# A change to a kernel

A Trainium2 kernel in Tile. Each change is traced through the code before it is run; then its result is given, and at the end why.

## The inputs

From the reference program:

~~~python
D_MODEL = 1024
BATCH = 1
SEQ = 256
DEPTH = 2
MLSTM_HEADS = 4
MLSTM_HEAD_DIM = D_MODEL // MLSTM_HEADS
MLSTM_WIDTH = MLSTM_HEADS * MLSTM_HEAD_DIM
MLSTM_CHUNK = 64
QK_CONV_WIDTH = 4
CONV_WIDTH = D_MODEL
SHORT_CONV_K = 3
D_FF = 3584
N_EXPERTS = 8
TOP_K = 2
N_DENSE = (DEPTH + 1) // 2
N_MOE = DEPTH // 2
ALPHA = (2 * DEPTH) ** 0.25
BETA = (8 * DEPTH) ** -0.25
LN_EPS = 1e-5
SPLIT_SIZES = (2 * MLSTM_WIDTH, MLSTM_WIDTH, MLSTM_WIDTH, MLSTM_HEADS, MLSTM_HEADS,
               CONV_WIDTH, CONV_WIDTH, CONV_WIDTH, D_MODEL, D_MODEL)
PROJ_WIDTH = sum(SPLIT_SIZES)
kernel_name = 'hybrid_mlstm_shortconv_moe_deepnorm'
_drawn_inputs = setup_inputs
def setup_inputs(seed: int = 0) -> dict:
    key = jax.random.key(seed)
    ks = jax.random.split(key, 20)
    f32 = jnp.float32
    nrm = lambda k, shape, scale: jax.random.normal(k, shape, f32) * scale
    D, H, W, Wc = D_MODEL, MLSTM_HEADS, MLSTM_WIDTH, CONV_WIDTH
    b_gates = jnp.concatenate(
        [nrm(ks[5], (DEPTH, H), 0.1),
         jnp.linspace(3.0, 6.0, H, dtype=f32)[None, :] + nrm(ks[6], (DEPTH, H), 0.1)], axis=-1)
    return {
        'x': nrm(ks[0], (BATCH, SEQ, D), 1.0),
        'c': nrm(ks[1], (BATCH, D), 1.0),
        'w_ada': nrm(ks[2], (DEPTH, D, 6 * D), 0.5 * D ** -0.5),
        'b_ada': nrm(ks[3], (DEPTH, 6 * D), 0.02),
        'w_in': nrm(ks[4], (DEPTH, D, PROJ_WIDTH), D ** -0.5),
        'b_gates': b_gates,
        'conv_qk': nrm(ks[7], (DEPTH, QK_CONV_WIDTH, 2 * W), QK_CONV_WIDTH ** -0.5),
        'hn_gain': 1.0 + nrm(ks[8], (DEPTH, W), 0.05),
        'conv_short': nrm(ks[9], (DEPTH, SHORT_CONV_K, Wc), SHORT_CONV_K ** -0.5),
        'w_out': nrm(ks[10], (DEPTH, D, D), BETA * D ** -0.5),
        'ln_g': 1.0 + nrm(ks[11], (DEPTH, 2, D), 0.05),
        'ln_b': nrm(ks[12], (DEPTH, 2, D), 0.02),
        'dense_w13': nrm(ks[13], (N_DENSE, D, 2 * D_FF), D ** -0.5),
        'dense_w2': nrm(ks[14], (N_DENSE, D_FF, D), BETA * D_FF ** -0.5),
        'w_router': nrm(ks[15], (N_MOE, D, N_EXPERTS), D ** -0.5),
        'moe_w13': nrm(ks[16], (N_MOE, N_EXPERTS, D, 2 * D_FF), D ** -0.5),
        'moe_w2': nrm(ks[17], (N_MOE, N_EXPERTS, D_FF, D), BETA * D_FF ** -0.5),
    }
def setup_inputs(seed=0):
    import zlib
    import numpy as np
    out = dict(_drawn_inputs(seed))
    spreads = {}
    factors = {'hn_gain': 3.098}
    for name, (base, spread) in spreads.items():
        noise = np.random.default_rng([zlib.crc32(name.encode()), seed]).standard_normal(out[name].shape)
        drawn = base * np.exp(spread * noise) if base else spread * noise
        out[name] = __import__('jax').numpy.asarray(drawn.astype(out[name].dtype))
    for name, factor in factors.items():
        out[name] = (out[name] * factor).astype(out[name].dtype)
    return out
~~~

## The kernel

This version passes the check below. Parts that the changes do not touch are left out, as marked.

~~~python
from contextlib import ExitStack
import concourse.bass as bass
import concourse.tile as tile
from concourse import mybir
from concourse._compat import with_exitstack
from concourse.masks import make_identity
F32 = mybir.dt.float32
F32R = mybir.dt.float32r
BF = mybir.dt.bfloat16
I32 = mybir.dt.int32
AF = mybir.ActivationFunctionType
OP = mybir.AluOpType
AX = mybir.AxisListType
D = 1024
S = 256
H = 4
DH = 256
FF = 3584
NE = 8
KC = D // 128
STEPS = FF // 512
ALPHA = 4.0 ** 0.25
EPS = 1e-5
OFF = 1000.0
NRAW = 5
C_QK, C_V, C_O, C_IG, C_FG = 0, 2048, 3072, 4096, 4100
C_CB, C_CC, C_CX, C_GA, C_GB = 4104, 5128, 6152, 7176, 8200
SH_A, SC_A, G_A, SH_F, SC_F, G_F = range(6)
@with_exitstack
def trunk(ctx: ExitStack, tc: tile.TileContext, x, c, w_ada, b_ada, w_in, b_gates, conv_qk,
          hn_gain, conv_short, w_out, ln_g, ln_b, dense_w13, dense_w2, w_router, moe_w13,
          moe_w2, out):
    nc = tc.nc
    V, A, T, G = nc.vector, nc.scalar, nc.tensor, nc.gpsimd
    const = ctx.enter_context(tc.tile_pool(name="const", bufs=1))
    wts = ctx.enter_context(tc.tile_pool(name="wts", bufs=3))
    big = ctx.enter_context(tc.tile_pool(name="big", bufs=6))
    half = ctx.enter_context(tc.tile_pool(name="half", bufs=5))
    rows = ctx.enter_context(tc.tile_pool(name="rows", bufs=1))
    small = ctx.enter_context(tc.tile_pool(name="small", bufs=2))
    psum = ctx.enter_context(tc.tile_pool(name="psum", bufs=8, space=bass.MemoryType.PSUM))
    def bank(shape=(128, 512), name="bank"):
        return psum.tile(list(shape), F32, tag="bank", name=name)
    def t8(name, dt=F32):
        return big.tile([128, KC, S], dt, tag="t8", name=name)
    def tok8(name, dt=F32):
        return big.tile([128, 2, D], dt, tag="t8", name=name)
    def h4(name, dt=F32, shape=(128, 4, S)):
        return half.tile(list(shape), dt, tag="h4", name=name)
    def bcast(src, n):
        return bass.AP(tensor=src.tensor, offset=src.offset, ap=[[0, 128], [1, n]])
    def split(hi, lo, src):
        A.copy(hi, src)
        V.tensor_tensor(lo, src, hi.bitcast(F32), op=OP.subtract)
    def unit(src):
        a = src.shape[1]
        raw = wts.tile([128, a, 2048 // a], F32, tag="raw", bufs=NRAW, name="raw")
        nc.sync.dma_start(raw, src)
        hi = wts.tile([128, a, 2048 // a], F32R, tag="hi", bufs=3, name="whi")
        lo = wts.tile([128, a, 2048 // a], F32R, tag="lo", bufs=3, name="wlo")
        split(hi, lo, raw)
        return hi, lo
    def kview(w):
        return w.rearrange("(c p) n -> p c n", p=128)
    ident = const.tile([128, 128], F32, name="ident")
    make_identity(nc, ident)
    ones = const.tile([128, 128], F32, name="ones")
    V.memset(ones, 1.0)
    neghalf = const.tile([128, 1], F32, name="neghalf")
    V.memset(neghalf, -0.5)
    cT = const.tile([128, 8], F32, name="cT")
    nc.scalar.dma_start(cT, c[0].rearrange("(p j) -> p j", j=8))
    cond = const.tile([128, 8], F32, name="cond")
    A.activation(cond, cT, AF.Silu)
    z = tok8("z_in")
    nc.scalar.dma_start(z, x[0].rearrange("(t p) d -> p t d", p=128))
    prm = []
    for l in range(2):
        r = small.tile([128, 128], F32, tag="prow", bufs=1, name="prow")
# ... lines 80 to 82 left out
        nc.scalar.dma_start(r[96:128], (ln_g, ln_b)[l].rearrange("l i (c p) -> (l i c) p", p=128))
        pt = bank()
        T.transpose(pt[:, 0:128], r, ident)
        t = const.tile([128, 128], F32, name=f"prm{l}")
        A.copy(t, pt[:, 0:128])
        prm.append(t)
    r = small.tile([128, 128], F32, tag="prow", bufs=1, name="prow")
    nc.scalar.dma_start(r[0:96], b_ada.rearrange("l (s p) -> (l s) p", p=128))
    pt = bank()
    T.transpose(pt[:, 0:96], r[0:96], ident[0:96, 0:96])
    badaT = const.tile([128, 96], F32, name="badaT")
    A.copy(badaT, pt[:, 0:96])
    bg = const.tile([64, 2], F32, name="bg")
    V.memset(bg, 0.0)
# ... lines 97 to 99 left out
    def lng_col(l, i):
        b = 96 + l * 16 + i * 8
        return prm[0][:, b:b + 8], prm[1][:, b:b + 8]
    sel = const.tile([4, H, 128], F32, name="sel")
    V.memset(sel, 1.0)
    G.affine_select(sel, sel, pattern=[[-1, H], [0, 128]], compare_op=OP.is_equal, fill=0.0,
                    base=0, channel_multiplier=1)
    wada = [w_ada[l].rearrange("(p j) n -> p j n", j=8) for l in range(2)]
    def ada_acc(l, s, hf):
        acc = small.tile([128, 512], F32, tag="acc", name="acc")
        c0 = s * D + hf * 512
        for jh in range(2):
            raw = wts.tile([128, 4, 512], F32, tag="raw", bufs=NRAW, name="raw")
            nc.sync.dma_start(raw, wada[l][:, jh * 4:jh * 4 + 4, c0:c0 + 512])
            for jj in range(4):
                j = jh * 4 + jj
                if j == 0:
                    V.tensor_scalar(acc, raw[:, jj], cond[:, j:j + 1], None, op0=OP.mult)
                else:
                    V.scalar_tensor_tensor(acc, raw[:, jj], cond[:, j:j + 1], acc, op0=OP.mult, op1=OP.add)
        return acc
    def ada_col(l, s, dst, plus, hf):
        acc = ada_acc(l, s, hf)
        pt = bank((128, 4, 128))
        for cc in range(4):
            T.matmul(pt[:, cc, :], acc[:, cc * 128:cc * 128 + 128], ones, start=True, stop=True)
        b0 = l * 48 + s * 8 + hf * 4
        V.scalar_tensor_tensor(dst[:, hf * 4:hf * 4 + 4], pt[:, :, 0], plus, badaT[:, b0:b0 + 4],
                               op0=OP.add, op1=OP.add)
    def ada_row(l, s, dst, hf):
        c0 = s * D + hf * 512
        d = dst[:, hf * 512:hf * 512 + 512]
        nc.scalar.dma_start(d, bcast(b_ada[l, c0:c0 + 512], 512))
        acc = ada_acc(l, s, hf)
        pt = bank()
        T.matmul(pt, ones, acc, start=True, stop=True)
        V.scalar_tensor_tensor(d, pt, 1.0, d, op0=OP.add, op1=OP.add)
    tasks = []
    def background(n=1):
        for _ in range(n):
            if tasks:
                tasks.pop(0)()
    def col_tasks(l, s, plus):
        dst = small.tile([128, 8], F32, tag="adac", bufs=4, name="adac")
        tasks.extend([lambda hf=hf: ada_col(l, s, dst, plus, hf) for hf in range(2)])
        return dst
    def row_tasks(l, s):
        dst = rows.tile([128, D], F32, tag="g1", bufs=2, name="g1")
        tasks.extend([lambda hf=hf: ada_row(l, s, dst, hf) for hf in range(2)])
        return dst
    def rsqrt_eps(dst, var):
        t = small.tile([128, 1], F32, tag="ve", bufs=4, name="ve")
        V.tensor_scalar(t, var, EPS, None, op0=OP.add)
        G.tensor_tensor(dst, t, neghalf, op=OP.pow)
    def standard(z, r, tb):
        st = small.tile([128, 2, 6], F32, tag="st", name="st")
        for hf in range(2):
            V.bn_stats(st[:, hf, :], r[:, hf])
        mv = small.tile([128, 2], F32, tag="mv", name="mv")
        V.bn_aggr(mv, st)
        rstd = small.tile([128, 1], F32, tag="rstd", name="rstd")
        rsqrt_eps(rstd, mv[:, 1:2])
        V.tensor_scalar(z[:, tb, :], r.rearrange("p a b -> p (a b)"), mv[:, 0:1], rstd,
                        op0=OP.subtract, op1=OP.mult)
    def norm(tb, y, xA, g1, z):
        r = h4("r", F32, (128, 2, 512))
        for hf in range(2):
            s = slice(hf * 512, hf * 512 + 512)
            V.tensor_tensor(r[:, hf], y[hf], g1[:, s], op=OP.mult)
            V.tensor_tensor(r[:, hf], r[:, hf], xA[:, tb, s], op=OP.add)
        standard(z, r, tb)
    def ln_rows(l, i):
        g = h4("lng", F32, (128, D))
        b = h4("lnb", F32, (128, D))
        nc.scalar.dma_start(g, bcast(ln_g[l, i], D))
        nc.scalar.dma_start(b, bcast(ln_b[l, i], D))
        return g, b
    def residual(z, l, i):
        g, b = ln_rows(l, i)
        xA = tok8("xA")
        for tb in range(2):
            V.scalar_tensor_tensor(xA[:, tb], z[:, tb], ALPHA, g, op0=OP.mult, op1=OP.mult)
            V.scalar_tensor_tensor(xA[:, tb], b, ALPHA, xA[:, tb], op0=OP.mult, op1=OP.add)
        return xA
    def fold(l, i, sc1, sh):
        g, b = lng_col(l, i)
        Gc = small.tile([128, 8], F32, tag="Gc", name="Gc")
        Bc = small.tile([128, 8], F32, tag="Bc", name="Bc")
        V.tensor_tensor(Gc, g, sc1, op=OP.mult)
        V.tensor_tensor(Bc, b, sc1, op=OP.mult)
        V.tensor_tensor(Bc, Bc, sh, op=OP.add)
        return Gc, Bc
    def affine_parts(hi, lo, src, g, b):
        n = src.shape[-1]
        A.activation(hi, src, AF.Identity, bias=b, scale=g)
        t = small.tile([128, 256], F32, tag="hf", bufs=3, name="hf")
        V.tensor_scalar(t[:, 0:n], src, g, b, op0=OP.mult, op1=OP.add)
        V.tensor_tensor(lo, t[:, 0:n], hi.bitcast(F32), op=OP.subtract)
    def make_h(z, Gc, Bc):
        hi, lo = t8("h_hi", F32R), t8("h_lo", F32R)
        for tb in range(2):
# ... lines 201 to 209 left out
        return hi, lo
    def group(w, c0, hi, lo):
        out_ = [bank((128, 2, S), name="grp") for _ in range(2)]
        for kh in range(2):
# ... lines 214 to 224 left out
        return out_
    def passes(o, ahi, alo, whi, wlo, start, stop):
        T.matmul(o, ahi, whi, start=start, stop=False)
        T.matmul(o, alo, whi, start=False, stop=False)
        T.matmul(o, ahi, wlo, start=False, stop=stop)
    def proj_units(y, units, k0, ahi, alo, start, stop, order):
        for tb in order:
            ts = slice(tb * 128, tb * 128 + 128)
            for ui, (whi, wlo) in enumerate(units):
                for kk in range(2):
                    k = k0 + 2 * ui + kk
                    for hf in range(2):
                        hs = slice(hf * 512, hf * 512 + 512)
                        passes(y[tb][hf], ahi[:, k, ts], alo[:, k, ts], whi[:, kk, hs], wlo[:, kk, hs],
                               start and ui == 0 and kk == 0, stop and ui == len(units) - 1 and kk == 1)
    def gates(mix, l, win, hi, lo):
        gst_hi = wts.tile([128, KC, 128], F32R, tag="hi", bufs=3, name="gst_hi")
        gst_lo = wts.tile([128, KC, 128], F32R, tag="lo", bufs=3, name="gst_lo")
        G.memset(gst_hi.bitcast(F32), 0.0)
        G.memset(gst_lo.bitcast(F32), 0.0)
        grow = mix.tile([36, S], F32, name="grow")
        G.memset(grow, 0.0)
        gr = mix.tile([128, KC, 8], F32, name="graw")
        nc.scalar.dma_start(gr, win[:, :, C_IG:C_IG + 8])
        for src, dst in ((slice(4, 8), slice(0, 4)), (slice(0, 4), slice(32, 36))):
            A.copy(gst_hi[:, :, dst], gr[:, :, src])
            V.tensor_tensor(gst_lo[:, :, dst], gr[:, :, src], gst_hi[:, :, dst].bitcast(F32), op=OP.subtract)
        pg = bank()
        for k in range(KC):
            T.matmul(pg[:, 0:S], gst_hi[:, k], hi[:, k], start=k == 0, stop=False)
            T.matmul(pg[:, 0:S], gst_hi[:, k], lo[:, k], start=False, stop=False)
            T.matmul(pg[:, 0:S], gst_lo[:, k], hi[:, k], start=False, stop=k == KC - 1)
        f, e, bb, r, M = (mix.tile([4, S], F32, name=n) for n in ("gf", "ge", "gb", "gr", "gM"))
        V.tensor_scalar(f, pg[0:4, 0:S], bg[0:4, l:l + 1], None, op0=OP.add)
        A.activation(r, pg[32:36, 0:S], AF.Identity, bias=bg[32:36, l:l + 1])
        V.scalar_tensor_tensor(e, f, -1.0, f, op0=OP.mult, op1=OP.min)
        A.activation(e, e, AF.Exp)
        A.activation(e, e, AF.Ln, bias=1.0)
        V.scalar_tensor_tensor(f, f, 0.0, e, op0=OP.min, op1=OP.subtract)
        V.tensor_tensor_scan(bb, ones[0:4, 0:1].to_broadcast([4, S]), f, 0.0, op0=OP.mult, op1=OP.add)
        V.tensor_tensor(r, r, bb, op=OP.subtract)
        V.tensor_tensor_scan(M, r, r, 0.0, op0=OP.max, op1=OP.max)
        V.tensor_tensor(e, bb, M, op=OP.add)
        V.tensor_copy(grow[0:4], r)
        A.activation(grow[32:36], e, AF.Exp, scale=-1.0)
        pc = bank((128, 2, 36))
        for tb in range(2):
            T.transpose(pc[:, tb], grow[:, tb * 128:tb * 128 + 128], ident[0:36, 0:36])
        gcol = mix.tile([128, 2, 36], F32, name="gcol")
        V.tensor_copy(gcol, pc)
        return M, gcol
    def qk_conv(mix, cpads, l, gi, banks, dst):
        for b in range(2):
            cp = cpads[(gi * 2 + b) % 2]
            A.copy(cp[:, :, 3:3 + S], banks[b])
            for m in range(2):
                ch = gi * 4 + b * 2 + m
                w = [prm[l][:, t * 16 + ch:t * 16 + ch + 1] for t in range(4)]
                t = mix.tile([128, S], F32, tag="cv", bufs=2, name="cv")
                V.tensor_scalar(t, cp[:, m, 0:S], w[0], None, op0=OP.mult)
                for j in range(1, 4):
                    V.scalar_tensor_tensor(t, cp[:, m, j:j + S], w[j], t, op0=OP.mult, op1=OP.add)
                A.activation(dst[:, ch % 8, :], t, AF.Silu)
    def head(mix, v_ext, h, q, k, M, gcol, hmT):
        pM = bank()
        T.matmul(pM[:, 0:S], sel[:, h], M, start=True, stop=True)
        W = mix.tile([128, 384], F32, tag="W", bufs=2, name="W")
        V.tensor_scalar(W[:, 0:256], pM[:, 0:S], gcol[:, 0, h:h + 1], 0.0, op0=OP.subtract, op1=OP.max)
        V.tensor_scalar(W[:, 256:384], pM[:, 128:S], gcol[:, 1, h:h + 1], 0.0, op0=OP.subtract, op1=OP.max)
        A.activation(W, W, AF.Exp, scale=-1.0)
# ... lines 295 to 302 left out
        P = mix.tile([128, 384], F32, tag="P", bufs=2, name="P")
        V.scalar_tensor_tensor(P, ps[:, 0:384], DH ** -0.5, W, op0=OP.mult, op1=OP.mult)
        pt = bank((128, 2, S))
        for tb in range(2):
# ... lines 307 to 313 left out
            d = mix.tile([128, 2], F32, tag="den", bufs=2, name="den")
# ... lines 315 to 318 left out
            hm = mix.tile([128, DH], F32, tag="hm", bufs=2, name="hm")
            A.activation(hm, pn[:, 0:DH], AF.Copy, scale=d[:, 0:1])
            st = mix.tile([128, 6], F32, tag="hst", bufs=2, name="hst")
            V.bn_stats(st, hm)
            mv = mix.tile([128, 2], F32, tag="hmv", bufs=2, name="hmv")
            V.bn_aggr(mv, st)
            rstd = mix.tile([128, 1], F32, tag="hrs", bufs=2, name="hrs")
# ... lines 326 to 331 left out
    def mixer(ctx, l, z, Gc, Bc, xA, g1):
        mix = ctx.enter_context(tc.tile_pool(name=f"mix{l}", bufs=1))
        cpads = [mix.tile([128, 2, S + 3], F32, name=f"cpad{i}") for i in range(2)]
        upads = [mix.tile([128, 2, S + 2], F32, name=f"upad{i}") for i in range(1)]
# ... lines 336 to 339 left out
        v_ext = mix.tile([128, 2, H, DH + 1], F32, name="v_ext")
        G.memset(v_ext[:, :, :, DH:DH + 1], 1.0)
        win = kview(w_in[l])
        hi, lo = make_h(z, Gc, Bc)
# ... lines 344 to 428 left out
        for tb in range(2):
            norm(tb, y[tb], xA, g1, z_out)
        return z_out
    def ffn(w13, w2, z, Gc, Bc, l, g1):
        a13, a2 = kview(w13), kview(w2)
        hi, lo = make_h(z, Gc, Bc)
        xA = residual(z, l, 0)
        y = [[bank() for _ in range(2)] for _ in range(2)]
        prev = None
        def down(j, ghi, glo):
            if j < STEPS - 1:
                for u in range(2):
                    f0 = j * 4 + 2 * u
                    proj_units(y, [unit(a2[:, f0:f0 + 2, :])], 2 * u, ghi, glo, j == 0 and u == 0, False, (0, 1))
            else:
                units = [unit(a2[:, j * 4 + 2 * u:j * 4 + 2 * u + 2, :]) for u in range(2)]
                proj_units(y, units, 0, ghi, glo, False, True, (0, 1))
# ... lines 446 to 464 left out
        for tb in range(2):
# ... lines 466 to 468 left out
    def moe(ctx, z, Gc, Bc, l, g1):
        const = ctx.enter_context(tc.tile_pool(name="mconst", bufs=1))
        small = ctx.enter_context(tc.tile_pool(name="msmall", bufs=2))
        xgs = ctx.enter_context(tc.tile_pool(name="xgs", bufs=1))
        wr = const.tile([128, KC, NE], F32, name="wr")
        nc.scalar.dma_start(wr, kview(w_router[0]))
        iota8 = const.tile([128, 2, NE], F32, name="iota8")
        G.iota(iota8, pattern=[[0, 2], [1, NE]], base=0, channel_multiplier=0, allow_small_or_imprecise_dtypes=True)
        slots = [const.tile([128, 128], F32, name=f"slots{i}") for i in range(2)]
        for i in range(2):
            G.iota(slots[i], pattern=[[1, 128]], base=128 * i - int(OFF), channel_multiplier=0,
                   allow_small_or_imprecise_dtypes=True)
        before = const.tile([128, 128], BF, name="before")
        V.memset(before, 1.0)
        G.affine_select(before, before, pattern=[[1, 128]], compare_op=OP.is_gt, fill=0.0, base=0,
                        channel_multiplier=-1)
        ones_b = const.tile([128, 128], BF, name="ones_b")
        V.memset(ones_b, 1.0)
        hf = t8("hf")
        for tb in range(2):
            for q in range(2):
# ... lines 490 to 498 left out
        for tb in range(2):
# ... lines 500 to 503 left out
        lgT = small.tile([NE, S], F32, tag="lgT", bufs=1, name="lgT")
        A.copy(lgT, pl[0:NE, 0:S])
        pt = bank((128, 2, NE))
        for tb in range(2):
            T.transpose(pt[:, tb], lgT[:, tb * 128:tb * 128 + 128], ident[0:NE, 0:NE])
        def r8(name, n=NE, dt=F32):
            return const.tile([128, 2, n], dt, name=name)
# ... lines 511 to 513 left out
        for i in range(2):
            V.tensor_reduce(m[i], lg, axis=AX.X, op=OP.max)
            V.tensor_tensor(eq, lg, m[i].to_broadcast([128, 2, NE]), op=OP.is_equal)
            V.scalar_tensor_tensor(eq, eq, -float(NE), iota8, op0=OP.mult, op1=OP.add)
            V.tensor_reduce(ix, eq, axis=AX.X, op=OP.min)
            V.tensor_tensor(oh[i], eq, ix.to_broadcast([128, 2, NE]), op=OP.is_equal)
            if i == 0:
                V.scalar_tensor_tensor(lg, oh[0], -3.0e38, lg, op0=OP.mult, op1=OP.add)
        mask = r8("mask", dt=BF)
        V.tensor_tensor(mask, oh[0], oh[1], op=OP.add)
        pp = bank((128, 3, NE))
        for o, parts in ((0, ((before, 0),)), (1, ((ones_b, 0), (before, 1))), (2, ((ones_b, 0), (ones_b, 1)))):
            for i, (w, tb) in enumerate(parts):
                T.matmul(pp[:, o], w, mask[:, tb], start=i == 0, stop=i == len(parts) - 1)
        pos = r8("pos")
        V.scalar_tensor_tensor(pos, mask, -OFF, pp[:, 0:2], op0=OP.mult, op1=OP.add)
        most = const.tile([128, 1], F32, name="most")
        V.tensor_reduce(most, pp[:, 2], axis=AX.X, op=OP.max)
        most_i = const.tile([128, 1], I32, name="most_i")
        V.tensor_copy(most_i, most)
        V.tensor_tensor(e2, m[1], m[0], op=OP.subtract)
        A.activation(e2, e2, AF.Exp)
        V.tensor_scalar(p[1], e2, 1.0, None, op0=OP.add)
        V.reciprocal(p[0], p[1])
        V.tensor_tensor(p[1], e2, p[0], op=OP.mult)
        gate = r8("gate")
        for i in range(2):
            V.tensor_tensor(oh[i], oh[i], p[i].to_broadcast([128, 2, NE]), op=OP.mult)
        V.tensor_tensor(gate, oh[0], oh[1], op=OP.add)
        acc = residual(z, l, 0)
        def gather(pcols, slot, odd):
            n = len(pcols)
            Dm = small.tile([128, 2, n, 128], F32R, tag="Dm", bufs=1, name="Dm")
            for tb in range(2):
                for i, pc in enumerate(pcols):
                    V.tensor_scalar(Dm[:, tb, i], slot, pc[:, tb], None, op0=OP.is_equal)
            hi = big.tile([128, KC, n, 128], F32R, tag="t8", name="x_hi")
            lo = (big, xgs)[odd].tile([128, KC, n, 128], F32R, tag=("t8", "xg")[odd], name="x_lo")
            for ch in range(KC):
                pt = bank()
                o = pt[:, 0:n * 128]
                i = 0
                for tb in range(2):
                    for zz in (zhi, zlo):
                        T.matmul(o, zz[:, tb, ch * 128:ch * 128 + 128], Dm[:, tb].rearrange("p n s -> p (n s)"),
                                 start=i == 0, stop=i == 3)
                        i += 1
                affine_parts(hi[:, ch].rearrange("p n s -> p (n s)"), lo[:, ch].rearrange("p n s -> p (n s)"), o,
                             Gc[:, ch:ch + 1], Bc[:, ch:ch + 1])
            return hi, lo
        def back(pc, gc, slot):
            pt = bank()
            for tb in range(2):
                t = small.tile([128, 128], F32, tag="Gt", name="Gt")
                V.tensor_scalar(t, slot, pc[:, tb], gc[:, tb], op0=OP.is_equal, op1=OP.mult)
                T.transpose(pt[:, tb * 128:tb * 128 + 128], t, ident)
            gs = small.tile([128, 1], F32, tag="gs", name="gs")
            V.tensor_reduce(gs, pt[:, 0:S], axis=AX.X, op=OP.add)
            DT = small.tile([128, S], F32R, tag="DT", name="DT")
            V.tensor_scalar(DT, pt[:, 0:S], 0.0, None, op0=OP.is_gt)
            return gs, DT
        def up(w13, j, hi, lo):
            o = []
            for c0 in (j * 512, FF + j * 512):
                pa = bank()
                for kh in range(2):
                    whi, wlo = unit(w13[:, kh * 4:kh * 4 + 4, c0:c0 + 512])
                    for kk in range(4):
                        k = kh * 4 + kk
                        passes(pa, hi[:, k], lo[:, k], whi[:, kk], wlo[:, kk], k == 0, k == KC - 1)
                if c0 < FF:
                    s = small.tile([128, 512], F32, tag="ms", name="ms")
                    A.activation(s, pa, AF.Silu)
                else:
                    V.tensor_tensor(s, pa, s, op=OP.mult)
            pt = bank((128, 4, 128))
            for cc in range(4):
                T.transpose(pt[:, cc], s[:, cc * 128:cc * 128 + 128], ident)
            ghi = small.tile([128, 4, 128], F32R, tag="mg_hi", name="mg_hi")
            glo = small.tile([128, 4, 128], F32R, tag="mg_lo", name="mg_lo")
            split(ghi, glo, pt)
            return ghi, glo
        def down(w2, j, y, ghi, glo):
            for u in range(2):
                f0 = j * 4 + 2 * u
                whi, wlo = unit(w2[:, f0:f0 + 2, :])
                for kk in range(2):
                    cc = 2 * u + kk
                    for hf_ in range(2):
                        hs = slice(hf_ * 512, hf_ * 512 + 512)
                        passes(y[hf_], ghi[:, cc], glo[:, cc], whi[:, kk, hs], wlo[:, kk, hs],
                               j == 0 and cc == 0, j == STEPS - 1 and cc == 3)
        def combine(y, gs, DT):
            yhi = h4("y_hi", F32R, (128, 2, 512))
            ylo = h4("y_lo", F32R, (128, 2, 512))
            for hf_ in range(2):
                t = small.tile([128, 512], F32, tag="ms", name="yf")
                V.scalar_tensor_tensor(t, y[hf_], gs, g1[:, hf_ * 512:hf_ * 512 + 512], op0=OP.mult, op1=OP.mult)
                split(yhi[:, hf_], ylo[:, hf_], t)
            for tb in range(2):
                for hf_ in range(2):
                    po = bank()
                    ts = slice(tb * 128, tb * 128 + 128)
                    T.matmul(po, DT[:, ts], yhi[:, hf_], start=True, stop=False)
                    T.matmul(po, DT[:, ts], ylo[:, hf_], start=False, stop=True)
                    a = acc[:, tb, hf_ * 512:hf_ * 512 + 512]
                    V.tensor_tensor(a, po, a, op=OP.add)
        def col(t, e):
            return t[:, :, e:e + 1]
        w13s = [kview(moe_w13[0, e]) for e in range(NE)]
        w2s = [kview(moe_w2[0, e]) for e in range(NE)]
        prev = None
        nxt = gather([col(pos, 0), col(pos, 1)], slots[0], 0)
        def finish(pv):
            e, j, y, bk, ghi, glo = pv
            down(w2s[e], j, y, ghi, glo)
            if j == STEPS - 1:
                combine(y, *bk)
        for e in range(NE):
            if e % 2 == 0:
                xhi, xlo = nxt
            bk = back(col(pos, e), col(gate, e), slots[0])
            y = [bank(), bank()]
            for j in range(STEPS):
                ghi, glo = up(w13s[e], j, xhi[:, :, e % 2], xlo[:, :, e % 2])
                if prev is not None:
                    finish(prev)
                prev = (e, j, y, bk, ghi, glo)
                if e % 2 == 1 and e < NE - 1 and j == 2:
                    nxt = gather([col(pos, e + 1), col(pos, e + 2)], slots[0], (e + 1) // 2 % 2)
        finish(prev)
        n = nc.values_load(most_i[0:1, 0:1], min_val=0, max_val=S)
        with tc.If(n > 128):
            cnt = const.tile([128, 1], F32, name="cnt")
            V.memset(cnt, 0.0)
            with tc.For_i(0, NE, 1) as e:
                w13 = moe_w13[0][bass.ds(e, 1)].rearrange("o (c p) n -> p (o c) n", p=128)
                w2 = moe_w2[0][bass.ds(e, 1)].rearrange("o (c p) n -> p (o c) n", p=128)
                one = small.tile([128, 2, NE], F32, tag="one", name="one")
                V.tensor_scalar(one, iota8, cnt, None, op0=OP.is_equal)
                pg = small.tile([128, 2, 2, 1], F32, tag="pg", name="pg")
                for i, src in enumerate((pos, gate)):
                    t = small.tile([128, 2, NE], F32, tag="one2", name="one2")
                    V.tensor_tensor(t, one, src, op=OP.mult)
                    V.tensor_reduce(pg[:, i], t, axis=AX.X, op=OP.add)
                V.tensor_scalar(cnt, cnt, 1.0, None, op0=OP.add)
                hi, lo = gather([pg[:, 0]], slots[1], 0)
                bk = back(pg[:, 0], pg[:, 1], slots[1])
                y = [bank(), bank()]
                for j in range(STEPS):
                    ghi, glo = up(w13, j, hi[:, :, 0], lo[:, :, 0])
                    down(w2, j, y, ghi, glo)
                combine(y, *bk)
        z_out = tok8("z_out")
        for tb in range(2):
            standard(z_out, acc[:, tb].rearrange("p (a b) -> p a b", a=2), tb)
        return z_out
    sh, sc1 = col_tasks(0, SH_A, 0.0), col_tasks(0, SC_A, 1.0)
    while tasks:
        background()
    def first_residual(z):
        xA = tok8("xA")
        V.tensor_scalar(xA, z, ALPHA, None, op0=OP.mult)
        return xA
# ... lines 678 to 688 left out
        Gc, Bc = fold(l, 0, sc1, sh)
# ... lines 690 to 696 left out
    for tb in range(2):
# ... lines 698 to 700 left out
_INS = ['x', 'c', 'w_ada', 'b_ada', 'w_in', 'b_gates', 'conv_qk', 'hn_gain', 'conv_short', 'w_out', 'ln_g',
        'ln_b', 'dense_w13', 'dense_w2', 'w_router', 'moe_w13', 'moe_w2']
_OUTS = [((1, 256, 1024), 'float32')]
def kernel(**inputs):
# ... lines 705 to 711 left out
    for name in _INS:
        a = _np.ascontiguousarray(inputs[name])
        arrays[f"in_{name}_dram"] = a
        args.append(nc.dram_tensor(f"in_{name}_dram", a.shape, _mybir.dt.from_np(a.dtype), kind="ExternalInput").ap())
    for i, (shape, dtype) in enumerate(_OUTS):
        dt = _mybir.dt.from_np(_np.dtype(dtype))
        args.append(nc.dram_tensor(f"out_{i}_dram", shape, dt, kind="ExternalOutput").ap())
# ... lines 719 to 724 left out
~~~

## The check

Each version is built for the chip and then run in the instruction-level simulator with its race detector on. The run must end, and the outputs must be finite and agree with the reference within bounds. A version can fail by a data race, a semaphore race, a deadlock, NaN or inf, wrong values, a read of memory that it has not written, or a refusal by the build. The simulator fills memory that was never written with NaN and refuses most reads of bytes that still belong to an earlier tile. Tile gives a tile its slot at its first write; tiles of one tag take their slots in the order in which the code first writes them, while other ready work may be reordered; a deadlock over slots is found when the kernel is built. The race detector takes semaphore waits and drains, with what follows from them, as order. Queue order serves between TensorE's matmuls and transposes, except in the row-tile case below; on another engine it does not order a compute instruction's write after an earlier compute instruction's read, whatever the distance. It also counts as data races, when nothing orders them, two engines on one PSUM bank and 32-partition quadrant, reads included; two matmuls from different row tiles of one tiling mode into one bank and quadrant; and two Pool instructions in which different Q7 cores both read or both write the same 16 partitions, the cores being counted from each operand's start partition. A wait on an engine's compute instruction covers its earlier compute instructions. Most reads of SBUF or PSUM bytes last written under another tensor's name are refused, padding included.

## Change 1, to the kernel above

~~~diff
--- before.py
+++ after.py
@@ -23,6 +23,7 @@
 EPS = 1e-5
 OFF = 1000.0
 NRAW = 5
+NR = NE - 1
 C_QK, C_V, C_O, C_IG, C_FG = 0, 2048, 3072, 4096, 4100
 C_CB, C_CC, C_CX, C_GA, C_GB = 4104, 5128, 6152, 7176, 8200
 SH_A, SC_A, G_A, SH_F, SC_F, G_F = range(6)
@@ -52,14 +53,18 @@
     def split(hi, lo, src):
         A.copy(hi, src)
         V.tensor_tensor(lo, src, hi.bitcast(F32), op=OP.subtract)
-    def unit(src):
+    def load(src):
         a = src.shape[1]
         raw = wts.tile([128, a, 2048 // a], F32, tag="raw", bufs=NRAW, name="raw")
         nc.sync.dma_start(raw, src)
-        hi = wts.tile([128, a, 2048 // a], F32R, tag="hi", bufs=3, name="whi")
-        lo = wts.tile([128, a, 2048 // a], F32R, tag="lo", bufs=3, name="wlo")
+        return raw
+    def convert(raw):
+        hi = wts.tile(list(raw.shape), F32R, tag="hi", bufs=3, name="whi")
+        lo = wts.tile(list(raw.shape), F32R, tag="lo", bufs=3, name="wlo")
         split(hi, lo, raw)
         return hi, lo
+    def unit(src):
+        return convert(load(src))
     def kview(w):
         return w.rearrange("(c p) n -> p c n", p=128)
     ident = const.tile([128, 128], F32, name="ident")
@@ -76,7 +81,7 @@
     nc.scalar.dma_start(z, x[0].rearrange("(t p) d -> p t d", p=128))
     prm = []
     for l in range(2):
-        r = small.tile([128, 128], F32, tag="prow", bufs=1, name="prow")
+        r = small.tile([128, 256], F32, tag="hf", bufs=3, name="prow")[:, 0:128]
         nc.scalar.dma_start(r[0:64], conv_qk[l].rearrange("t (c p) -> (t c) p", p=128))
         nc.scalar.dma_start(r[64:88], conv_short[l].rearrange("t (c p) -> (t c) p", p=128))
         nc.scalar.dma_start(r[88:96], hn_gain[l].rearrange("(c p) -> c p", p=128))
@@ -86,7 +91,7 @@
         t = const.tile([128, 128], F32, name=f"prm{l}")
         A.copy(t, pt[:, 0:128])
         prm.append(t)
-    r = small.tile([128, 128], F32, tag="prow", bufs=1, name="prow")
+    r = small.tile([128, 256], F32, tag="hf", bufs=3, name="prow")[:, 0:128]
     nc.scalar.dma_start(r[0:96], b_ada.rearrange("l (s p) -> (l s) p", p=128))
     pt = bank()
     T.transpose(pt[:, 0:96], r[0:96], ident[0:96, 0:96])
@@ -106,15 +111,14 @@
                     base=0, channel_multiplier=1)
     wada = [w_ada[l].rearrange("(p j) n -> p j n", j=8) for l in range(2)]
     def ada_acc(l, s, hf):
-        acc = small.tile([128, 512], F32, tag="acc", name="acc")
         c0 = s * D + hf * 512
         for jh in range(2):
-            raw = wts.tile([128, 4, 512], F32, tag="raw", bufs=NRAW, name="raw")
-            nc.sync.dma_start(raw, wada[l][:, jh * 4:jh * 4 + 4, c0:c0 + 512])
+            raw = load(wada[l][:, jh * 4:jh * 4 + 4, c0:c0 + 512])
             for jj in range(4):
                 j = jh * 4 + jj
                 if j == 0:
-                    V.tensor_scalar(acc, raw[:, jj], cond[:, j:j + 1], None, op0=OP.mult)
+                    acc = raw[:, 0]
+                    V.tensor_scalar(acc, acc, cond[:, 0:1], None, op0=OP.mult)
                 else:
                     V.scalar_tensor_tensor(acc, raw[:, jj], cond[:, j:j + 1], acc, op0=OP.mult, op1=OP.add)
         return acc
@@ -474,10 +478,12 @@
         nc.scalar.dma_start(wr, kview(w_router[0]))
         iota8 = const.tile([128, 2, NE], F32, name="iota8")
         G.iota(iota8, pattern=[[0, 2], [1, NE]], base=0, channel_multiplier=0, allow_small_or_imprecise_dtypes=True)
-        slots = [const.tile([128, 128], F32, name=f"slots{i}") for i in range(2)]
+        slots = [const.tile([128, 128], F32, name=f"slots{i}") for i in range(3)]
         for i in range(2):
             G.iota(slots[i], pattern=[[1, 128]], base=128 * i - int(OFF), channel_multiplier=0,
                    allow_small_or_imprecise_dtypes=True)
+        G.iota(slots[2].rearrange("p (a b) -> p a b", a=2), pattern=[[0, 2], [1, 64]], base=128 - int(OFF),
+               channel_multiplier=0, allow_small_or_imprecise_dtypes=True)
         before = const.tile([128, 128], BF, name="before")
         V.memset(before, 1.0)
         G.affine_select(before, before, pattern=[[1, 128]], compare_op=OP.is_gt, fill=0.0, base=0,
@@ -522,15 +528,40 @@
         mask = r8("mask", dt=BF)
         V.tensor_tensor(mask, oh[0], oh[1], op=OP.add)
         pp = bank((128, 3, NE))
-        for o, parts in ((0, ((before, 0),)), (1, ((ones_b, 0), (before, 1))), (2, ((ones_b, 0), (ones_b, 1)))):
+        for o, parts in ((2, ((ones_b, 0), (ones_b, 1))), (0, ((before, 0),)), (1, ((ones_b, 0), (before, 1)))):
             for i, (w, tb) in enumerate(parts):
                 T.matmul(pp[:, o], w, mask[:, tb], start=i == 0, stop=i == len(parts) - 1)
+        cnt = const.tile([128, NE], F32, name="cnt")
+        V.tensor_copy(cnt, pp[:, 2])
+        key = const.tile([128, NR], F32, name="key")
+        V.scalar_tensor_tensor(key, cnt[:, 0:NR], float(NE), iota8[:, 0, 0:NR], op0=OP.mult, op1=OP.subtract)
+        above = const.tile([128, NR, NR], F32, name="above")
+        V.tensor_tensor(above, key[:, None, :].to_broadcast([128, NR, NR]),
+                        key[:, :, None].to_broadcast([128, NR, NR]), op=OP.is_gt)
+        rank = const.tile([128, NR], F32, name="rank")
+        V.tensor_reduce(rank, above, axis=AX.X, op=OP.add)
+        sel_r = const.tile([128, NR, NR], F32, name="sel_r")
+        V.tensor_tensor(sel_r, rank[:, None, :].to_broadcast([128, NR, NR]),
+                        iota8[:, 0, 0:NR][:, :, None].to_broadcast([128, NR, NR]), op=OP.is_equal)
+        def ranked(src, dst):
+            t = small.tile([128, NR, NR], F32, tag="rk", name="rk")
+            V.tensor_tensor(t, sel_r, src[:, None, 0:NR].to_broadcast([128, NR, NR]), op=OP.mult)
+            V.tensor_reduce(dst, t, axis=AX.X, op=OP.add)
+        eid = const.tile([128, NR], F32, name="eid")
+        ranked(iota8[:, 0], eid)
+        ints = const.tile([128, NE], I32, name="ints")
+        V.tensor_copy(ints[:, 0:NR], eid)
+        cs = const.tile([128, NR], F32, name="cs")
+        ranked(cnt, cs)
+        over = const.tile([128, 3], F32, name="over")
+        V.tensor_scalar(over[:, 0:1], cnt[:, NR:NE], 128.0, None, op0=OP.is_gt)
+        V.tensor_scalar(over[:, 1:2], cs[:, 0:1], 192.0, None, op0=OP.is_gt)
+        V.tensor_scalar(over[:, 2:3], cs[:, 1:2], 128.0, None, op0=OP.is_gt)
+        most = const.tile([128, 1], F32, name="most")
+        V.tensor_reduce(most, over, axis=AX.X, op=OP.max)
+        V.tensor_copy(ints[:, NR:NE], most)
         pos = r8("pos")
         V.scalar_tensor_tensor(pos, mask, -OFF, pp[:, 0:2], op0=OP.mult, op1=OP.add)
-        most = const.tile([128, 1], F32, name="most")
-        V.tensor_reduce(most, pp[:, 2], axis=AX.X, op=OP.max)
-        most_i = const.tile([128, 1], I32, name="most_i")
-        V.tensor_copy(most_i, most)
         V.tensor_tensor(e2, m[1], m[0], op=OP.subtract)
         A.activation(e2, e2, AF.Exp)
         V.tensor_scalar(p[1], e2, 1.0, None, op0=OP.add)
@@ -540,12 +571,16 @@
         for i in range(2):
             V.tensor_tensor(oh[i], oh[i], p[i].to_broadcast([128, 2, NE]), op=OP.mult)
         V.tensor_tensor(gate, oh[0], oh[1], op=OP.add)
+        pos_r, gate_r = r8("pos_r", NR), r8("gate_r", NR)
+        for tb in range(2):
+            ranked(pos[:, tb], pos_r[:, tb])
+            ranked(gate[:, tb], gate_r[:, tb])
         acc = residual(z, l, 0)
-        def gather(pcols, slot, odd):
-            n = len(pcols)
+        def gather(blocks, odd):
+            n = len(blocks)
             Dm = small.tile([128, 2, n, 128], F32R, tag="Dm", bufs=1, name="Dm")
             for tb in range(2):
-                for i, pc in enumerate(pcols):
+                for i, (pc, gc, slot, narrow) in enumerate(blocks):
                     V.tensor_scalar(Dm[:, tb, i], slot, pc[:, tb], None, op0=OP.is_equal)
             hi = big.tile([128, KC, n, 128], F32R, tag="t8", name="x_hi")
             lo = (big, xgs)[odd].tile([128, KC, n, 128], F32R, tag=("t8", "xg")[odd], name="x_lo")
@@ -558,56 +593,90 @@
                         T.matmul(o, zz[:, tb, ch * 128:ch * 128 + 128], Dm[:, tb].rearrange("p n s -> p (n s)"),
                                  start=i == 0, stop=i == 3)
                         i += 1
-                affine_parts(hi[:, ch].rearrange("p n s -> p (n s)"), lo[:, ch].rearrange("p n s -> p (n s)"), o,
-                             Gc[:, ch:ch + 1], Bc[:, ch:ch + 1])
-            return hi, lo
-        def back(pc, gc, slot):
+                g, b = Gc[:, ch:ch + 1], Bc[:, ch:ch + 1]
+                if any(bl[3] for bl in blocks):
+                    for i, bl in enumerate(blocks):
+                        w = 64 if bl[3] else 128
+                        d = hi[:, ch, i, 64:128] if bl[3] else lo[:, ch, i]
+                        affine_parts(hi[:, ch, i, 0:w], d, pt[:, i * 128:i * 128 + w], g, b)
+                else:
+                    affine_parts(hi[:, ch].rearrange("p n s -> p (n s)"), lo[:, ch].rearrange("p n s -> p (n s)"), o,
+                                 g, b)
+            return [(hi[:, :, i], None if bl[3] else lo[:, :, i], bl) for i, bl in enumerate(blocks)]
+        def back(block):
+            pc, gc, slot, narrow = block
             pt = bank()
             for tb in range(2):
                 t = small.tile([128, 128], F32, tag="Gt", name="Gt")
                 V.tensor_scalar(t, slot, pc[:, tb], gc[:, tb], op0=OP.is_equal, op1=OP.mult)
                 T.transpose(pt[:, tb * 128:tb * 128 + 128], t, ident)
-            gs = small.tile([128, 1], F32, tag="gs", name="gs")
+            gs = small.tile([128, 1], F32, tag="gs", bufs=4, name="gs")
             V.tensor_reduce(gs, pt[:, 0:S], axis=AX.X, op=OP.add)
-            DT = small.tile([128, S], F32R, tag="DT", name="DT")
+            DT = small.tile([128, S], F32R, tag="DT", bufs=3, name="DT")
             V.tensor_scalar(DT, pt[:, 0:S], 0.0, None, op0=OP.is_gt)
             return gs, DT
-        def up(w13, j, hi, lo):
-            o = []
+        def block_passes(o, hi, lo, whi, wlo, start, stop):
+            if lo is None:
+                T.matmul(o, hi, whi, start=start, stop=False)
+                T.matmul(o, hi, wlo, start=False, stop=stop)
+            else:
+                passes(o, hi, lo, whi, wlo, start, stop)
+        ready = []
+        def next_unit(src):
+            return ready.pop(0)() if ready else unit(src)
+        def up(w13, j, xs):
+            s = [small.tile([128, 512], F32, tag="ms", bufs=3, name="ms") for _ in xs]
             for c0 in (j * 512, FF + j * 512):
-                pa = bank()
+                pa = [bank() for _ in xs]
                 for kh in range(2):
-                    whi, wlo = unit(w13[:, kh * 4:kh * 4 + 4, c0:c0 + 512])
-                    for kk in range(4):
-                        k = kh * 4 + kk
-                        passes(pa, hi[:, k], lo[:, k], whi[:, kk], wlo[:, kk], k == 0, k == KC - 1)
-                if c0 < FF:
-                    s = small.tile([128, 512], F32, tag="ms", name="ms")
-                    A.activation(s, pa, AF.Silu)
+                    whi, wlo = next_unit(w13[:, kh * 4:kh * 4 + 4, c0:c0 + 512])
+                    for i, (hi, lo, bl) in enumerate(xs):
+                        for kk in range(4):
+                            k = kh * 4 + kk
+                            block_passes(pa[i], hi[:, k], None if lo is None else lo[:, k], whi[:, kk], wlo[:, kk],
+                                         k == 0, k == KC - 1)
+                for i, (hi, lo, bl) in enumerate(xs):
+                    src, dst = pa[i], s[i]
+                    if lo is None:
+                        t = small.tile([128, 512], F32, tag="ms", bufs=3, name="mt")[0:64]
+                        A.copy(t, src[64:128])
+                        V.tensor_tensor(t, src[0:64], t, op=OP.add)
+                        src, dst = t, dst[0:64]
+                    if c0 < FF:
+                        A.activation(dst, src, AF.Silu)
+                    else:
+                        V.tensor_tensor(dst, src, dst, op=OP.mult)
+            out_ = []
+            for i, (hi, lo, bl) in enumerate(xs):
+                n = 64 if lo is None else 128
+                pt = bank((128, 4, n))
+                for cc in range(4):
+                    T.transpose(pt[:, cc], s[i][0:n, cc * 128:cc * 128 + 128], ident[0:n, 0:n])
+                ghi = small.tile([128, 4, 128], F32R, tag="mg_hi", bufs=3, name="mg_hi")
+                if lo is None:
+                    split(ghi[:, :, 0:64], ghi[:, :, 64:128], pt)
+                    out_.append((ghi, None))
                 else:
-                    V.tensor_tensor(s, pa, s, op=OP.mult)
-            pt = bank((128, 4, 128))
-            for cc in range(4):
-                T.transpose(pt[:, cc], s[:, cc * 128:cc * 128 + 128], ident)
-            ghi = small.tile([128, 4, 128], F32R, tag="mg_hi", name="mg_hi")
-            glo = small.tile([128, 4, 128], F32R, tag="mg_lo", name="mg_lo")
-            split(ghi, glo, pt)
-            return ghi, glo
-        def down(w2, j, y, ghi, glo):
+                    glo = small.tile([128, 4, 128], F32R, tag="mg_lo", bufs=2, name="mg_lo")
+                    split(ghi, glo, pt)
+                    out_.append((ghi, glo))
+            return out_
+        def down(w2, j, ys, gs_):
             for u in range(2):
                 f0 = j * 4 + 2 * u
-                whi, wlo = unit(w2[:, f0:f0 + 2, :])
-                for kk in range(2):
-                    cc = 2 * u + kk
-                    for hf_ in range(2):
-                        hs = slice(hf_ * 512, hf_ * 512 + 512)
-                        passes(y[hf_], ghi[:, cc], glo[:, cc], whi[:, kk, hs], wlo[:, kk, hs],
-                               j == 0 and cc == 0, j == STEPS - 1 and cc == 3)
+                whi, wlo = next_unit(w2[:, f0:f0 + 2, :])
+                for y, (ghi, glo) in zip(ys, gs_):
+                    for kk in range(2):
+                        cc = 2 * u + kk
+                        for hf_ in range(2):
+                            hs = slice(hf_ * 512, hf_ * 512 + 512)
+                            block_passes(y[hf_], ghi[:, cc], None if glo is None else glo[:, cc], whi[:, kk, hs],
+                                         wlo[:, kk, hs], j == 0 and cc == 0, j == STEPS - 1 and cc == 3)
         def combine(y, gs, DT):
             yhi = h4("y_hi", F32R, (128, 2, 512))
             ylo = h4("y_lo", F32R, (128, 2, 512))
             for hf_ in range(2):
-                t = small.tile([128, 512], F32, tag="ms", name="yf")
+                t = small.tile([128, 512], F32, tag="ms", bufs=3, name="yf")
                 V.scalar_tensor_tensor(t, y[hf_], gs, g1[:, hf_ * 512:hf_ * 512 + 512], op0=OP.mult, op1=OP.mult)
                 split(yhi[:, hf_], ylo[:, hf_], t)
             for tb in range(2):
@@ -620,50 +689,87 @@
                     V.tensor_tensor(a, po, a, op=OP.add)
         def col(t, e):
             return t[:, :, e:e + 1]
-        w13s = [kview(moe_w13[0, e]) for e in range(NE)]
-        w2s = [kview(moe_w2[0, e]) for e in range(NE)]
-        prev = None
-        nxt = gather([col(pos, 0), col(pos, 1)], slots[0], 0)
-        def finish(pv):
-            e, j, y, bk, ghi, glo = pv
-            down(w2s[e], j, y, ghi, glo)
-            if j == STEPS - 1:
-                combine(y, *bk)
-        for e in range(NE):
-            if e % 2 == 0:
-                xhi, xlo = nxt
-            bk = back(col(pos, e), col(gate, e), slots[0])
-            y = [bank(), bank()]
-            for j in range(STEPS):
-                ghi, glo = up(w13s[e], j, xhi[:, :, e % 2], xlo[:, :, e % 2])
-                if prev is not None:
-                    finish(prev)
-                prev = (e, j, y, bk, ghi, glo)
-                if e % 2 == 1 and e < NE - 1 and j == 2:
-                    nxt = gather([col(pos, e + 1), col(pos, e + 2)], slots[0], (e + 1) // 2 % 2)
-        finish(prev)
-        n = nc.values_load(most_i[0:1, 0:1], min_val=0, max_val=S)
-        with tc.If(n > 128):
-            cnt = const.tile([128, 1], F32, name="cnt")
-            V.memset(cnt, 0.0)
+        def dyn(w, e):
+            return w[0][bass.ds(e, 1)].rearrange("o (c p) n -> p (o c) n", p=128)
+        last = NE - 1
+        w13_l, w2_l = kview(moe_w13[0, last]), kview(moe_w2[0, last])
+        regs = [nc.values_load(ints[0:1, r:r + 1], engines=[mybir.EngineType.SP], min_val=0, max_val=last)
+                for r in range(NR)]
+        other = nc.values_load(ints[0:1, NR:NE], min_val=0, max_val=1)
+        first = [w13_l[:, kh * 4:kh * 4 + 4, c0:c0 + 512] for c0 in (0, FF) for kh in range(2)]
+        first += [w13_l[:, kh * 4:kh * 4 + 4, c0:c0 + 512] for c0 in (512, FF + 512) for kh in range(2)]
+        for i, src in enumerate(first[0:3 + NRAW]):
+            raw = load(src)
+            if i < 3:
+                hl = convert(raw)
+                ready.append(lambda hl=hl: hl)
+            else:
+                ready.append(lambda raw=raw: convert(raw))
+        held = list(ready)
+        with tc.If(other < 1) as cond_:
+            experts = [(w13_l, w2_l, [(col(pos, last), col(gate, last), slots[0], False)])]
+            for r in range(NR):
+                pc, gc = col(pos_r, r), col(gate_r, r)
+                bl = [(pc, gc, slots[0], False)]
+                if r == 0:
+                    bl.append((pc, gc, slots[2], True))
+                experts.append((dyn(moe_w13, regs[r]), dyn(moe_w2, regs[r]), bl))
+            blocks = [bl for e in experts for bl in e[2]]
+            made = []
+            done = 0
+            def more(n):
+                nonlocal done
+                if done < n and done < len(blocks):
+                    made.extend(gather(blocks[done:done + 2], done // 2 % 2))
+                    done += 2
+            prev = None
+            def finish(pv):
+                w2, j, ys, bk, gs_ = pv
+                if j == 0:
+                    ys.extend([bank(), bank()] for _ in gs_)
+                down(w2, j, ys, gs_)
+                if j == STEPS - 1:
+                    for y, b_ in zip(ys, bk):
+                        combine(y, *b_)
+            at = 0
+            more(1)
+            for w13, w2, bls in experts:
+                more(at + len(bls))
+                xs = made[at:at + len(bls)]
+                at += len(bls)
+                ys = []
+                for j in range(STEPS):
+                    gs_ = up(w13, j, xs)
+                    if prev is not None:
+                        finish(prev)
+                    if j == 0:
+                        bk = [back(bl) for bl in bls]
+                    if j == 2:
+                        more(at + 1)
+                    prev = (w2, j, ys, bk, gs_)
+            finish(prev)
+        with cond_.Else():
+            ctr = const.tile([128, 1], F32, name="ctr")
+            V.memset(ctr, 0.0)
             with tc.For_i(0, NE, 1) as e:
-                w13 = moe_w13[0][bass.ds(e, 1)].rearrange("o (c p) n -> p (o c) n", p=128)
-                w2 = moe_w2[0][bass.ds(e, 1)].rearrange("o (c p) n -> p (o c) n", p=128)
                 one = small.tile([128, 2, NE], F32, tag="one", name="one")
-                V.tensor_scalar(one, iota8, cnt, None, op0=OP.is_equal)
+                V.tensor_scalar(one, iota8, ctr, None, op0=OP.is_equal)
                 pg = small.tile([128, 2, 2, 1], F32, tag="pg", name="pg")
                 for i, src in enumerate((pos, gate)):
                     t = small.tile([128, 2, NE], F32, tag="one2", name="one2")
                     V.tensor_tensor(t, one, src, op=OP.mult)
                     V.tensor_reduce(pg[:, i], t, axis=AX.X, op=OP.add)
-                V.tensor_scalar(cnt, cnt, 1.0, None, op0=OP.add)
-                hi, lo = gather([pg[:, 0]], slots[1], 0)
-                bk = back(pg[:, 0], pg[:, 1], slots[1])
-                y = [bank(), bank()]
+                V.tensor_scalar(ctr, ctr, 1.0, None, op0=OP.add)
+                bls = [(pg[:, 0], pg[:, 1], slots[i], False) for i in range(2)]
+                xs = gather(bls, 0)
+                ys = []
                 for j in range(STEPS):
-                    ghi, glo = up(w13, j, hi[:, :, 0], lo[:, :, 0])
-                    down(w2, j, y, ghi, glo)
-                combine(y, *bk)
+                    gs_ = up(dyn(moe_w13, e), j, xs)
+                    if j == 0:
+                        ys = [[bank(), bank()] for _ in bls]
+                    down(dyn(moe_w2, e), j, ys, gs_)
+                for y, bl in zip(ys, bls):
+                    combine(y, *back(bl))
         z_out = tok8("z_out")
         for tb in range(2):
             standard(z_out, acc[:, tb].rearrange("p (a b) -> p a b", a=2), tb)
~~~

### Trace

1. Hunks in order.
- `NR = 7`; `unit` split into `load` (tag raw, 5 slots) and `convert` (tags hi, lo, 3 slots each).
- `prow` moves to tag hf (3 slots), as a 128-column view.
- `ada_acc`: `acc` becomes `raw[:, 0]`; tag acc disappears.
- `slots[2]` added by a third iota.
- `pp` group order 2, 0, 1; new `cnt`, `key`, `above`, `rank`, `sel_r`, `eid`, `ints`, `cs`, `over`; `pos_r`, `gate_r`.
- `gather`, `up`, `down` take block lists and a narrow form, `back` one block; ms 3 slots, mg_hi 3, mg_lo 2, gs 4, DT 3.
- Expert loop: eight units loaded before `tc.If(other < 1)`; `If` runs 8 experts over 9 blocks; `Else` holds a `For_i` over two wide blocks.

2. `prow` and `ada_acc`. The transposes read `r` (written by the DMAs to rows 0:64, 64:88, 88:96, 96:128) and `r[0:96]`; columns 128:256 are never read. `acc` holds one raw slot until its matmul, plus one for `jh == 1`: 2 of 5. The in-place `tensor_scalar` has identical input and output. `raw[:, 0]` of the second load is read as data at j = 4, while `acc` still names the first tile, since `acc = raw[:, 0]` runs only at `j == 0`.

3. `pp`. Groups run one after another, each begun with `start=i == 0`. The Trainium skill page "PSUM — Partial Sum Buffer" states that a first matmul clears the written-bits, not the data, so the finished `pp[:, 2]` survives the later starts. All readers are on VectorE.

4. Ranking. `key = 8*cnt - e` is distinct per expert, so `rank` is a permutation of 0..6; `sel_r[r, e]` is 1 where `rank[e] == r`, giving `eid[r]` in 0..6. `ints[:, 0:7]` and `ints[:, 7:8]` are both written before `values_load`. `other` is 0 when expert 7 and the second-ranked count are at most 128 and the top count at most 192. The mean count is 512/8 = 64; the branch taken depends on data.

5. Narrow arithmetic. `slots[2]` holds 128..191 minus 1000, twice. `hi[:, ch, i, 0:64]` gets the high part and `64:128` the low part, so PSUM rows 0:64 and 64:128 are summed in `up`. `V.tensor_tensor(t, src[0:64], t)` has one PSUM input, both at partition 0. ScalarE reads quadrants 2-3 and VectorE quadrants 0-1, ordered through `t`. In `down` the halves again land on rows 0:64 and 64:128; `back` yields the same gate and `DT` rows for both halves, so `combine` adds them. The `lo[:, :, 1]` part is unwritten, and `gather` returns `None` for it.

6. PSUM slots in `If`. `gather` pairs: (expert 7, r0 wide), (r0 narrow, r1), and so on; the last call has n = 1. For r0 at j ≥ 1: four `ys` banks live, two `pa`, which are freed once `s` is written, then two more `pa` and two `pt`: at most 8, with releases needing no new bank. At j == 6, `combine` takes `po` with 4 plus 1. In `Else` the count is 4 plus 2 plus 2 likewise.

7. ms, mg_hi, mg_lo for r0. ms: `s[0]`, `t`, `s[1]` take the 3 slots; the second `t` needs the first `t` freed, which happens after the Silu that writes `s[1]`. mg_hi at j = 1: `prev` holds 2, wide takes the third, narrow waits for `down(j=0)`. Does `down` wait on that blocked split? Its converts need hi/lo slots of `up(j=1)`, freed by matmuls that do not need mg_hi; its banks are available. With ready work reordered, no cycle forms. mg_lo holds prev wide plus new wide: 2.

8. Prefetch before `If`. `first[0:3 + NRAW]` is 8 loads. Loads 0-2 are converted at once: raw slots are released after `split`, and hi and lo reach 3 of 3. Loads 3-7 then hold raw 5 of 5. All earlier users of these tags finish without depending on the `If`, so the eight loads complete. On entry to the conditional, raw, hi and lo are all full.

9. `If` branch consumption. `up(j=0)` pops 4 entries and `up(j=1)` pops 4, matching `first` in order (c0 = 0, FF, 512, FF + 512). `ready` is empty when `down(j=0)` calls `next_unit`. The values match. The slots are another matter: the fourth pop runs `convert(raw)`, which allocates a new hi tile inside the `If`, while the three hi slots belong to tiles first written outside it. Is one of them released inside the block? A release follows all accessors of the tile, and here the accessors lie in a branch that may not run. The tile was written unconditionally, so its release has to hold on both paths; whether the builder emits it per branch or after the conditional is not shown in the code. `held = list(ready)` is assigned and never used.

10. `Else` branch. `ready` is a Python list emptied while `If` is traced, so `next_unit` calls `unit(src)` from the first trip. No line in `Else` reads the 3 converted pairs or the 5 raw tiles. Its first `load` needs a raw slot: `raw = wts.tile(..., tag="raw", bufs=NRAW)`. All 5 are held by tiles whose only readers stand in the other branch. If releases sit inside `If`, the `Else` path never passes them; if they sit after the conditional, both branches wait for slots that come free only when the block ends. The block is scheduled as one unit, so in either placement some allocation has no releasing instruction ahead of it on its own path. The earlier version entered `tc.If(n > 128)` after `finish(prev)`, with no tile of raw, hi or lo live, so that condition is new. Both branches are built regardless of `other`, so a slot cycle shows at build time.

11. Space. Gone: acc 2×2 KiB, prow 0.5 KiB. Added: ms +2, mg_hi +2, DT +1, `slots[2]` +0.5 KiB, and under 1 KiB of ranking tiles; about +2 KiB net. Pools of `mixer` are partly left out, so no total can be formed.

12. Registers. `regs` are loaded for SP only, and `dyn(...)` views are used only by `nc.sync.dma_start` in `load`. `other` is loaded without an engine list, for the branch. Lines of `mixer` and `moe` that call `unit` or define `zhi`, `m`, `p` are left out; `unit` keeps its signature.

13. Weighing. The arithmetic, indices and in-branch slot counts close. The fault that remains is the set of eleven tiles that fill raw, hi and lo across the conditional, read in one branch only, with both branches allocating from the same tags. The forecast is a slot deadlock found at build. A builder refusal over tiles crossing the branch, or lack of space, ranks second; a pass needs the builder to free these slots at `Else` entry and mid-`If`.

Verdict before the run: it deadlocks (chance of passing: 36 in 100).

### Result

The version deadlocked.

~~~text
DeadlockException: Deadlock detected!
Tile whi_8399 (needed by I-8401, InstTensorCopy from kernel.py::54) is waiting for a slot of tag 'hi' of pool 'wts' (bufs=3); all of that tag's slots are held by whi_8253, whi_8259, whi_8265.
Tile raw_8516 (needed by I-8517, InstDMACopy from kernel.py::59) is waiting for a slot of tag 'raw' (without tag= or offset=, a tile's tag is its name) of pool 'wts' (bufs=5); all of that tag's slots are held by raw_8269, raw_8271, raw_8273, raw_8275, raw_8277.
Tile Gt_9473 (needed by I-9474, InstTensorScalarPtr from kernel.py::611) is waiting for a slot of tag 'Gt' (without tag= or offset=, a tile's tag is its name) of pool 'msmall' (bufs=2); all of that tag's slots are held by Gt_8426, Gt_8429.
Tile Dm_11079 (needed by I-11080, InstTensorScalarPtr from kernel.py::584) is waiting for a slot of tag 'Dm' (without tag= or offset=, a tile's tag is its name) of pool 'msmall' (bufs=1); all of that tag's slots are held by Dm_9162.
If the tiles on a line above must be live at the same time, raise bufs= for their tag or give some of them another tag.
  line 825, in kernel: with _tile.TileContext(nc) as tc:
~~~

## Trying a fix

Steps 9 and 13 found it: `whi_8399` is the fourth pop inside the `If`, waiting on `whi_8253`, `whi_8259` and `whi_8265`, written outside; `raw_8516` waits on five outside raws. The repair keeps both tags' tiles within one branch, so the prefetch loop moves there.

~~~diff
--- before.py
+++ after.py
@@ -699,13 +699,12 @@
         first = [w13_l[:, kh * 4:kh * 4 + 4, c0:c0 + 512] for c0 in (0, FF) for kh in range(2)]
         first += [w13_l[:, kh * 4:kh * 4 + 4, c0:c0 + 512] for c0 in (512, FF + 512) for kh in range(2)]
-        for i, src in enumerate(first[0:3 + NRAW]):
-            raw = load(src)
-            if i < 3:
-                hl = convert(raw)
-                ready.append(lambda hl=hl: hl)
-            else:
-                ready.append(lambda raw=raw: convert(raw))
-        held = list(ready)
         with tc.If(other < 1) as cond_:
+            for i, src in enumerate(first[0:3 + NRAW]):
+                raw = load(src)
+                if i < 3:
+                    hl = convert(raw)
+                    ready.append(lambda hl=hl: hl)
+                else:
+                    ready.append(lambda raw=raw: convert(raw))
             experts = [(w13_l, w2_l, [(col(pos, last), col(gate, last), slots[0], False)])]
             for r in range(NR):
~~~

All eight prefetched units are now written, read and released in the `If`, ahead of its first gather; the fourth conversion waits only for matmuls of the first unit. The `Else` starts with the three tags free. The `Gt` and `Dm` waits look like followers of the blocked conversion. Slot counts in the branch close at 8 banks, 6 `t8` and 3 `mg_hi`. Registers, left-out lines and a fault hidden behind the deadlock remain as risks. Chance of passing: 79 in 100.

The patched version passed the check.

The build now orders both branches and the values agree; the patched version was not run on a chip. The patch cures the fault for the check. It gives up starting the eight loads and three conversions before the branch, and drops the unused `held`. "both tags' tiles" is too few: the moved loop fills three tags, raw, hi and lo. The sentence that all eight units are "written, read and released" ahead of the first gather is false. Only the eight loads and three conversions stand ahead of it. The other five conversions are made by the pops in `up`, and the matmuls that read the units come after the gather whose output they use. No run tested the stall in `Else` alone.

## Why change 1 failed

The deciding rule is read from the holders that the message lists for `hi`, and the patch bears it out: a tile first written before the conditional and read inside it keeps its slot while the block runs, even once its matmuls inside the block are traced. A tag filled in that way can give the block no further slot.

The earlier kernel had the same `split` and `dma_start` work, but entered `tc.If(n > 128)` only after `finish(prev)`, with no raw, hi or lo tile pending.

On a chip. The build stops while the instructions are being ordered, so no program exists and nothing reaches a chip.

The trace in hindsight. Steps 8 and 9 decided it: raw, hi and lo full on entry, and the fourth pop allocating a hi tile inside `If`. Step 9 left the release point open; the message settles that the slots are not released in time for the block. Step 10 put its weight on the first `load` in `Else`, but the ids place raw_8516 likely in `If`, and no run isolated a stall in `Else`.

Step 5 names the wrong unwritten part, with no bearing on the fault. The narrow block is the first of its pair, as the pairs in step 6 show, so the part of `lo` left unwritten is `lo[:, :, 0]`, and `lo[:, :, 1]` is written for r1. `gather` returns `None` for the narrow block, as the step says.

One count in step 11 is false, though it has no bearing on the fault: the ranking tiles, with two slots of `rk`, come to 1,084 bytes a partition before padding, just over 1 KiB rather than under it. The in-branch slot counts of steps 6 and 7 are untouched by the patch, and the patched version built with them. What steps 11 and 12 left open, space and registers, did not stop it either.

To carry over. When a change prefetches into pool tiles before a `tc.If`, count per tag the tiles written before the block and read inside it, and treat their slots as held for the whole block. If the slots left in the tag are fewer than the block needs at once, none being the plainest case, expect a slot deadlock at build.
